# A change to a kernel

A Trainium2 kernel in Tile. Each change is traced through the code before it is run; then its result is given, and at the end why.

## The inputs

From the reference program:

~~~python
D_MODEL = 1024
BATCH = 1
SEQ = 2048
DEPTH = 1
N_META = 16
D_SSD = D_MODEL
SSD_HEAD_DIM = 64
SSD_HEADS = D_SSD // SSD_HEAD_DIM
SSD_GROUPS = 4
SSD_STATE = 128
SSD_CONV_K = 4
SSD_CHUNK = 128
SSD_CONV_DIM = D_SSD + 2 * SSD_GROUPS * SSD_STATE
GLA_HEADS = 4
GLA_DK = D_MODEL // 2
GLA_DV = D_MODEL
GLA_HEAD_K = GLA_DK // GLA_HEADS
GLA_HEAD_V = GLA_DV // GLA_HEADS
GLA_GATE_RANK = 16
GLA_GATE_TEMP = 16.0
GLA_CHUNK = 64
N_BRANCH = 2
D_BRANCH = D_MODEL
IN_WIDTHS = (
    D_SSD,
    SSD_CONV_DIM,
    SSD_HEADS,
    GLA_DK,
    GLA_DK,
    GLA_DV,
    GLA_DV,
    GLA_GATE_RANK,
    N_BRANCH * D_MODEL,
)
N_IN = sum(IN_WIDTHS)
EPS = 1e-6
kernel_name = "hybrid_ssd_gla_gated_merge"
_drawn_inputs = setup_inputs
def setup_inputs(seed: int = 0) -> dict:
    key = jax.random.key(seed)
    ks = jax.random.split(key, 16)
    f32 = jnp.float32
    nrm = jax.random.normal
    x = nrm(ks[0], (BATCH, SEQ, D_MODEL), f32)
    meta_tokens = nrm(ks[1], (N_META, D_MODEL), f32)
    norm_w = 1.0 + 0.02 * nrm(ks[2], (DEPTH, D_MODEL), f32)
    w_in = nrm(ks[3], (DEPTH, D_MODEL, N_IN), f32) * D_MODEL ** -0.5
    conv_w = nrm(ks[4], (DEPTH, SSD_CONV_K, SSD_CONV_DIM), f32) * SSD_CONV_K ** -0.5
    conv_b = 0.02 * nrm(ks[5], (DEPTH, SSD_CONV_DIM), f32)
    dt_init = jnp.exp(jax.random.uniform(ks[6], (DEPTH, SSD_HEADS), f32,
                                         minval=math.log(1e-3), maxval=math.log(1e-1)))
    dt_bias = dt_init + jnp.log(-jnp.expm1(-dt_init))
    a_log = jnp.log(jax.random.uniform(ks[7], (DEPTH, SSD_HEADS), f32, minval=1.0, maxval=16.0))
    d_skip = 1.0 + 0.1 * nrm(ks[8], (DEPTH, SSD_HEADS), f32)
    ssd_norm_w = 1.0 + 0.02 * nrm(ks[9], (DEPTH, D_SSD), f32)
    gla_gate_w2 = nrm(ks[10], (DEPTH, GLA_GATE_RANK, GLA_DK), f32) * GLA_GATE_RANK ** -0.5
    gla_gate_b = 0.5 * nrm(ks[11], (DEPTH, GLA_DK), f32)
    gla_norm_w = 1.0 + 0.02 * nrm(ks[12], (DEPTH, GLA_HEAD_V), f32)
    w_branch = nrm(ks[13], (DEPTH, N_BRANCH, D_BRANCH, D_MODEL), f32) * D_BRANCH ** -0.5
    w_out = nrm(ks[14], (DEPTH, D_MODEL, D_MODEL), f32) * D_MODEL ** -0.5
    final_norm_w = 1.0 + 0.02 * nrm(ks[15], (D_MODEL,), f32)
    return {"x": x, "meta_tokens": meta_tokens, "norm_w": norm_w, "w_in": w_in,
            "conv_w": conv_w, "conv_b": conv_b, "dt_bias": dt_bias, "a_log": a_log,
            "d_skip": d_skip, "ssd_norm_w": ssd_norm_w, "gla_gate_w2": gla_gate_w2,
            "gla_gate_b": gla_gate_b, "gla_norm_w": gla_norm_w, "w_branch": w_branch,
            "w_out": w_out, "final_norm_w": final_norm_w}
def setup_inputs(seed=0):
    import zlib
    import numpy as np
    out = dict(_drawn_inputs(seed))
    spreads = {}
    factors = {'norm_w': 3.013,
     'conv_b': 19.448,
     'ssd_norm_w': 200.0,
     'gla_norm_w': 106.192,
     'final_norm_w': 23.433,
     'd_skip': 62.073}
    for name, (base, spread) in spreads.items():
        noise = np.random.default_rng([zlib.crc32(name.encode()), seed]).standard_normal(out[name].shape)
        drawn = base * np.exp(spread * noise) if base else spread * noise
        out[name] = __import__('jax').numpy.asarray(drawn.astype(out[name].dtype))
    for name, factor in factors.items():
        out[name] = (out[name] * factor).astype(out[name].dtype)
    return out
~~~

## The kernel

This version passes the check below. Parts that the changes do not touch are left out, as marked.

~~~python
from contextlib import ExitStack
import concourse.bass as bass
import concourse.tile as tile
from concourse import mybir
from concourse._compat import with_exitstack
F32 = mybir.dt.float32
F32R = mybir.dt.float32r
BF16 = mybir.dt.bfloat16
U8 = mybir.dt.uint8
AF = mybir.ActivationFunctionType
ALU = mybir.AluOpType
P = 128
D = 1024
KT = 8
META = 16
BLK = 512
NCH = BLK // P
SG = 4
GH = 4
NH = 16
EPS = 1e-6
NWR = 3
NSQ = 5
NT4 = 5
NACT = 8
NC1 = 8
NAS = 6
LATE_G = 2
LEVELS = (64, 32, 16, 8, 4, 2)
NMSK = len(LEVELS) + 1
QSCALE = 128.0 ** -0.5
ITEMP = 1.0 / 16.0
T_SSD = 0
T_GLA = 16
T_GATE = 32
@with_exitstack
def trunk_kernel(ctx: ExitStack, tc: tile.TileContext, xm, xmt, w_feat, w_tok, w_zm, w_br, w_o,
                 cf32, cmsk, pvec, fnw, hvec, gw2, out):
    nc = tc.nc
    seq = xm.shape[0] - META
    nblk = seq // BLK
    cnt = [0]
    def mk(pool, shape, dt, tag, **kw):
        cnt[0] += 1
        return pool.tile(shape, dt, tag=tag, name=f"{tag}_{cnt[0]}", **kw)
    base = ctx.enter_context(tc.tile_pool(name="base", bufs=1))
    wdram = ctx.enter_context(tc.tile_pool(name="wdram", bufs=1, space=bass.MemoryType.DRAM))
    dpool = ctx.enter_context(tc.tile_pool(name="dpool", bufs=2, space=bass.MemoryType.DRAM))
    mhalf = base.tile([P, 4], F32, name="mhalf")
    nc.vector.memset(mhalf, -0.5)
    def left(name):
        return wdram.tile([P, BLK], F32, tag=name, name=name, bufs=1)
    u_left = [[left(f"u_{b}_{kt}") for kt in range(KT)] for b in range(nblk)]
    y_left = [[[left(f"y{n}_{b}_{kt}") for kt in range(KT)] for b in range(nblk)] for n in range(2)]
    HB = BLK // 2
    UNIT = 2 * BLK
    nsb = seq // UNIT
    def make_sums(pool, tag, nb, braw, sums, j, c, store):
        cs = slice(c * HB, (c + 1) * HB)
        pair = [mk(pool, [P, 512], F32, tag, bufs=nb).rearrange("p (i c) -> p i c", i=2) for _ in range(2)]
        for r, (k, t) in zip((t[:, i] for t in pair for i in range(2)), ((0, 1), (0, 0), (1, 1), (1, 0))):
            nc.sync.dma_start(r, braw(4 * k + j, t)[:, cs])
        yield
        (b12, b11), (b22, b21) = [(t[:, 0], t[:, 1]) for t in pair]
        for o, x, y in ((b11, b12, b11), (b12, b22, b12), (b22, b22, b11), (b21, b21, b22)):
            nc.gpsimd.tensor_tensor(o, x, y, op=ALU.subtract)
        yield
        for dst, src in zip(sums, pair):
            store.dma_start(dst[j][:, :, cs], src)
    def new_sums(name):
        return [[wdram.tile([P, 2, BLK], F32, tag=f"{name}_t{i}_{j}", name=f"{name}_t{i}_{j}", bufs=1)
                 for j in range(4)] for i in range(2)]
    def braw_u(s):
        return lambda k, t: u_left[2 * s + t][k]
    def braw_y(n, s):
        return lambda k, t: y_left[n][2 * s + t][k]
    def braw_o(k, t):
        return w_o[t, :, k * BLK:(k + 1) * BLK]
# ... lines 79 to 82 left out
    late = []
# ... lines 84 to 91 left out
    ueven = ctx.enter_context(tc.tile_pool(name="ueven", bufs=KT))
    inputs = ctx.enter_context(ExitStack())
    spool = inputs.enter_context(tc.tile_pool(name="spool", bufs=2))
    uodd = inputs.enter_context(tc.tile_pool(name="uodd", bufs=KT))
    wpool = inputs.enter_context(tc.tile_pool(name="wpool", bufs=3))
    first = ctx.enter_context(ExitStack())
    def pool1(name, bufs):
        return first.enter_context(tc.tile_pool(name=name, bufs=bufs, side="right"))
    bpool, wk, sm, const = pool1("bpool", 1), pool1("wk", 2), pool1("sm", 4), pool1("const", 1)
    pj = ctx.enter_context(tc.tile_pool(name="pj", bufs=3, space=bass.MemoryType.PSUM))
    pt = ctx.enter_context(tc.tile_pool(name="pt", bufs=3, space=bass.MemoryType.PSUM))
    pc = ctx.enter_context(tc.tile_pool(name="pc", bufs=2, space=bass.MemoryType.PSUM))
    def bank(pool, tag):
        return mk(pool, [P, 512], F32, tag)
    cst = const.tile([P, 4, P], F32, name="cst")
# ... lines 107 to 109 left out
    pv = const.tile([P, 118], F32, name="pv")
# ... lines 111 to 117 left out
    ones_r = const.tile([P, P], F32R, name="ones_r")
# ... lines 119 to 122 left out
    s_ssd = const.tile([P, SG, 256], F32, name="s_ssd")
    s_gla = const.tile([P, GH, 256], F32, name="s_gla")
    tails = const.tile([P, 16, 3], F32, name="tails")
    nc.vector.memset(tails, 0.0)
    kept, unsaved = {}, []
    def load_w(key, src):
# ... lines 129 to 132 left out
        else:
# ... lines 134 to 137 left out
            kept[key] = wdram.tile([P, 2, n], F32, tag="k_" + key, name="k_" + key, bufs=1)
# ... lines 139 to 141 left out
    def load_raw(src):
        raw = mk(wpool, [P, 512], F32, "wr", bufs=NWR)[:, :src.shape[-1]]
        nc.sync.dma_start(raw, src)
        return raw
    def save(n):
        while len(unsaved) > n:
            nc.sync.dma_start(*unsaved.pop(0))
    def accum(ps, stat, mov, first, last, **kw):
        (sh, sl), (mh, ml) = stat, mov
        nc.tensor.matmul(ps, sh, mh, start=first, stop=False, **kw)
        nc.tensor.matmul(ps, sh, ml, start=False, stop=False, **kw)
        nc.tensor.matmul(ps, sl, mh, start=False, stop=last, **kw)
    def proj_feat(key, src, segs, moving):
        pss = [bank(pj, "pj") for _ in segs]
        for half in range(2):
            h, lo = load_w(f"{key}_{half}", src[:, half * 512:(half + 1) * 512])
            for k4 in range(4):
                kt = half * 4 + k4
                cs = slice(k4 * P, (k4 + 1) * P)
                for ps, (a, n) in zip(pss, segs):
                    accum(ps[:, :n], (h[:, cs], lo[:, cs]), moving(kt, a, n), kt == 0, kt == KT - 1)
        return pss
    def proj_tok(key, src, u, starts, banks, width=256, per=2, sub=None):
        nq = KT // per
        opened = set()
# ... lines 167 to 179 left out
    def halves_of(pool, tag):
        bks = [bank(pool, tag) for _ in range(2)]
        return bks, [(i // 2, bks[i // 2][:, i % 2 * 256:(i % 2 + 1) * 256]) for i in range(4)]
    def rstd_of(ssq, n, scale):
        r = mk(sm, [P, 4], F32, "rstd")
        nc.vector.tensor_scalar(r[:, :n], ssq, scale, EPS, op0=ALU.mult, op1=ALU.add)
        nc.gpsimd.tensor_tensor(r[:, :n], r[:, :n], mhalf[:, :n], op=ALU.pow)
        return r
    def split(h, lo, src):
        nc.scalar.activation(h, src, AF.Copy)
        nc.vector.tensor_tensor(lo, src, h.bitcast(F32), op=ALU.subtract)
    def u_tile(b):
        return mk(uodd, [P, 2, BLK], F32R, "uo") if b % 2 else mk(ueven, [P, 2, META + BLK], F32R, "ue")
    def load_u(b):
# ... lines 194 to 196 left out
        u = []
        def rows_load(r0, n, i=None):
            xt = mk(wk, [P, D], F32, "tok4", bufs=NT4) if i is None else mk(spool, [P, META + BLK], F32, "acc")[:, :BLK]
            nc.sync.dma_start(xt[:n], xm[r0:r0 + n, :] if i is None else xm[r0:r0 + n, i * BLK:(i + 1) * BLK])
            return xt
        def rstd_rows(ss, n):
            r = mk(sm, [P, 1], F32, "rs1")
            nc.vector.tensor_scalar(r[:n], ss[:n], 1.0 / D, EPS, op0=ALU.mult, op1=ALU.add)
            nc.gpsimd.tensor_tensor(r[:n], r[:n], mhalf[:n, 0:1], op=ALU.pow)
            return r
        def rows_rstd(r0, n, vector):
            ss = mk(sm, [P, 1], F32, "ss")
            xt = rows_load(r0, n)
            if vector:
                nc.vector.scalar_tensor_tensor(xt[:n], xt[:n], 1.0, xt[:n], op0=ALU.mult, op1=ALU.mult,
                                               accum_out=ss[:n])
            else:
                nc.scalar.activation(xt[:n], xt[:n], AF.Square, accum_out=ss[:n])
            return rstd_rows(ss, n)
# ... lines 216 to 265 left out
    def fetch_u(b):
        next_u[b] = yield from load_u(b)
# ... lines 268 to 270 left out
    hv = const.tile([P, 2, NH], F32, name="hv")
    nc.sync.dma_start(hv, hvec)
    hcw = const.tile([P, 16, 4], F32, name="hcw")
    nc.vector.tensor_scalar(hcw, conv_w, 0.5, None, op0=ALU.mult)
    hcb = const.tile([P, 16], F32, name="hcb")
    nc.vector.tensor_scalar(hcb, conv_b, 0.5, None, op0=ALU.mult)
    hsw = const.tile([P, 8], F32, name="hsw")
    nc.vector.tensor_scalar(hsw, ssd_w, 0.5, None, op0=ALU.mult)
    hgw = const.tile([P, 2], F32, name="hgw")
    nc.vector.tensor_scalar(hgw, gla_w, 0.5, None, op0=ALU.mult)
    nega = const.tile([P, NH], F32, name="nega")
    nc.scalar.activation(nega, hv[:, 1], AF.Exp)
    nc.vector.tensor_scalar(nega, nega, -1.0, None, op0=ALU.mult)
    w2 = const.tile([48, 512], F32R, name="w2")
    msk = const.tile([P, NMSK, P], U8, name="msk")
    def late_constants():
        w2r = mk(wk, [P, META + BLK], F32, "act", bufs=NACT)[:48, :512]
        for i in range(3):
            nc.sync.dma_start(w2r[16 * i:16 * i + 16, :], gw2)
        nc.scalar.activation(w2, w2r, AF.Copy)
        nc.vector.tensor_tensor(w2[32:48], w2r[32:48], w2[32:48].bitcast(F32), op=ALU.subtract)
        mstg = mk(wk, [P, D], F32, "tok4", bufs=NT4)[:, :NMSK * P]
        nc.sync.dma_start(mstg, cmsk)
        nc.vector.tensor_copy(msk.rearrange("p l t -> p (l t)"), mstg)
# ... lines 295 to 317 left out
        def t80(tag):
            return mk(sm, [P, 5, NH], F32, tag, bufs=1)[:, :nck]
# ... lines 320 to 327 left out
        nc.scalar.activation(e, e, AF.Exp, scale=-1.0)
# ... lines 329 to 338 left out
        ps = bank(pt, "pt")
        nc.tensor.matmul(ps[:, :nck * NH], tri, x.rearrange("p c h -> p (c h)"), start=True, stop=True)
        nc.vector.tensor_copy(tkc[:, :nck].rearrange("p c h -> p (c h)"), ps[:, :nck * NH])
        ps = bank(pt, "pt")
# ... lines 343 to 354 left out
        ps = bank(pt, "pt")
# ... lines 356 to 407 left out
        for ps, dst in done:
# ... lines 409 to 432 left out
    def fetch_cb(o, g, c):
        cbs[g, c] = cb = mk(spool, [P, 4, P], F32, "cb", bufs=3)
        nc.scalar.dma_start(cb, o.cumd[4 * g:4 * g + 4, c * P:(c + 1) * P].unsqueeze(0).to_broadcast([P, 4, P]))
    def ssd_scan(o, g, feats, zs):
# ... lines 437 to 442 left out
        def hb(t, n):
            return t.unsqueeze(2).to_broadcast([n, 4, 64])
# ... lines 445 to 453 left out
        def meta_state():
            ps = bank(pc, "pc")
            nc.tensor.matmul(ps[:, :256], btm[:META], xw[:META].rearrange("p a c -> p (a c)"),
                             start=True, stop=True)
            nc.vector.tensor_copy(s_ssd[:, g], ps[:, :256])
# ... lines 459 to 466 left out
        ssq = mk(sm, [P, 4], F32, "ssq")
        held = {}
        def before(c):
# ... lines 470 to 484 left out
            bt = mk(wk, [P, P], F32, "bt")
            nc.scalar.activation(bt, ps[:, 256:384], AF.Copy)
            dm = mk(wk, [P, 4, P], F32, "sq", bufs=NSQ)
            for h in range(4):
                nc.scalar.activation(dm[:, h], cb[:, h], AF.Relu, scale=-1.0,
                                     bias=tkc[:, ci, 4 * g + h:4 * g + h + 1])
            nc.scalar.activation(dm, dm, AF.Exp, scale=-1.0)
            nc.vector.tensor_tensor(dm, dm, scm[:, c].unsqueeze(1).to_broadcast([P, 4, P]), op=ALU.mult)
            held[c] = xdt, xw, bt, dm
        def after(c):
            a = m0 + c * P
            ci = ci0 + c
            xdt, xw, bt, dm = held.pop(c)
            py = bank(pc, "pc")
            for h in range(4):
                nc.tensor.matmul(py[:, h * 64:(h + 1) * 64], dm[:, h], xdt[:, h], start=True, stop=True)
            nc.tensor.matmul(py[:, 256:512], cf[:, a:a + P], s_ssd[:, g], start=True, stop=True)
            pst = bank(pc, "pc")
            nc.tensor.matmul(pst[:, :256], bt, xw.rearrange("p a c -> p (a c)"), start=True, stop=True)
            sv = s_ssd[:, g].rearrange("p (h c) -> p h c", c=64)
            nc.gpsimd.tensor_tensor(sv, sv, hb(dec[:, ci, hs], P), op=ALU.mult)
            nc.vector.tensor_tensor(s_ssd[:, g], s_ssd[:, g], pst[:, :256], op=ALU.add)
            yo = mk(wk, [P, 4, 64], F32, "c1", bufs=NC1)
            nc.vector.tensor_tensor(yo, py[:, 256:512].rearrange("p (h c) -> p h c", c=64),
                                    hb(ecu[:, ci, hs], P), op=ALU.mult)
            yof = yo.rearrange("p a c -> p (a c)")
            nc.vector.tensor_tensor(yof, yof, py[:, 0:256], op=ALU.add)
            nc.vector.tensor_tensor(yof, yof, yt[:, c], op=ALU.add)
            nc.vector.tensor_tensor(yt[:, c], yof, zs[:, c], op=ALU.mult)
            jk = mk(wk, [P, 256], BF16, "junk", bufs=1)
            nc.scalar.activation(jk, yt[:, c], AF.Square, accum_out=ssq[:, c:c + 1])
        before(0)
        yield
# ... lines 518 to 525 left out
        yield
        r = rstd_of(ssq, 4, 1.0 / 1024)
        for c in range(NCH):
            nc.scalar.activation(yt[:, c], yt[:, c], AF.Identity, scale=r[:, c:c + 1])
        yield
        for j in range(2):
# ... lines 532 to 534 left out
            yo = mk(wk, [P, BLK], F32, "gg", bufs=4)
            nc.scalar.activation(yo, ps, AF.Identity, scale=hsw[:, 2 * g + j:2 * g + j + 1])
            nc.scalar.dma_start(y_left[0][o.b][2 * g + j], yo)
    def gla_proj(o, h):
# ... lines 539 to 541 left out
        ps, = proj_feat(f"g{t0}", w_feat[t0], o.segs_real, o.mov)
        nc.scalar.activation(qs[:, :BLK], ps, AF.Copy, scale=QSCALE)
        yield
        kf = mk(wk, [P, META + BLK], F32, "act", bufs=NACT)
        for ps, (a, n) in zip(proj_feat(f"g{t0 + 1}", w_feat[t0 + 1], o.segs_all, o.mov), o.segs_all):
# ... lines 547 to 549 left out
        vl = mk(wk, [P, NCH, 256], F32R, "tok4", bufs=NT4)
        vm = None
        pss, places = halves_of(pj, "pj")
        if m0:
            vm = mk(wk, [P, 256], F32, "c1", bufs=NC1)[:META]
            pv5 = bank(pt, "pt")
            places.append((2, pv5[:, :256]))
        yield from proj_tok(f"v{h}", w_tok[SG + h], o.u, o.starts + [0] * o.ci0, places)
        last, gs = o.b == nblk - 1 and h >= LATE_G, []
        if last:
            begin(gla_scan(o, h, qs, kf, (vh, vl), vm, gs, h == GH - 1))
        if m0:
            nc.scalar.activation(vm, pv5[:META, :256], AF.Copy)
        for r, ps in enumerate(pss):
            split(*[t[:, 2 * r:2 * r + 2].rearrange("p c f -> p (c f)") for t in (vh, vl)], ps)
        yield
        if last and h < GH - 1:
            late_g.append(gla_gates(o, h, gs))
            return
        for gen in late_g:
            yield from gen
        late_g.clear()
        yield from gla_gates(o, h, gs)
        if not last:
            begin(gla_scan(o, h, qs, kf, (vh, vl), vm, gs))
    late_g = []
    def gla_gates(o, h, gs):
        t0 = T_GLA + 4 * h
        for j in range(2):
            ps, = proj_feat(f"g{t0 + 2 + j}", w_feat[t0 + 2 + j], o.segs_real, o.mov)
            gg = mk(wk, [P, BLK], F32, "gg", bufs=4)
            nc.scalar.activation(gg, ps, AF.Tanh, scale=0.5)
            nc.vector.scalar_tensor_tensor(gg, gg, 1.0, ps, op0=ALU.add, op1=ALU.mult)
            gs.append(gg)
            yield
    def gla_scan(o, h, qs, kf, vt, vm, gs, last=False):
        m0, tt = o.m0, o.tt
        gf = o.g_all[:, h, :tt]
# ... lines 588 to 592 left out
        gl = mk(sm, [P, NCH + 1], F32, "gl")
        nc.scalar.activation(gl[:, :NCH], grc[:, :, P - 1], AF.Copy, scale=ITEMP)
        if m0:
            nc.scalar.activation(gl[:, NCH:], gf[:, META - 1:META], AF.Copy, scale=ITEMP)
            nc.scalar.activation(kd[:, :META], gf[:, :META], AF.Exp, scale=-ITEMP, bias=gl[:, NCH:])
        for c in range(NCH):
            cs = slice(m0 + c * P, m0 + (c + 1) * P)
            nc.scalar.activation(kd[:, cs], gf[:, cs], AF.Exp, scale=-ITEMP, bias=gl[:, c:c + 1])
        nc.vector.tensor_tensor(kd[:, :tt], kd[:, :tt], kf[:, :tt], op=ALU.mult)
        egl = mk(sm, [P, NCH], F32, "egl")
        nc.scalar.activation(egl, gl[:, :NCH], AF.Exp)
        qg = mk(wk, [P, META + BLK], F32, "act", bufs=NACT)[:, :BLK]
        nc.scalar.activation(qg, gr, AF.Exp, scale=ITEMP)
        nc.vector.tensor_tensor(qg, qg, q, op=ALU.mult)
        xa = mk(wk, [P, 2, P], F32, "c1", bufs=NC1)
        kqs = {}
        def level_in(half):
            nb = BLK // (2 * half)
            npc = P // (2 * half)
            def view(t):
                return t.rearrange("p (b two h) -> p b two h", two=2, h=half)
            def view5(t):
                return t.rearrange("p (r o b two h) -> p r o b two h", o=2, b=npc, two=2, h=half)
# ... lines 616 to 618 left out
            nc.vector.tensor_tensor(
                ex.rearrange("p (b s) -> p b s", s=2 * half), gr.rearrange("p (b s) -> p b s", s=2 * half),
                view(gr)[:, :, 0, half - 1:half].to_broadcast([P, nb, 2 * half]), op=ALU.subtract)
            nc.scalar.activation(ev[:, :, 0], ev[:, :, 0], AF.Exp, scale=-ITEMP)
            nc.scalar.activation(ev[:, :, 1], ev[:, :, 1], AF.Exp, scale=ITEMP)
            nc.vector.tensor_tensor(view(kq)[:, :, 0], ev[:, :, 0], view(k)[:, :, 0], op=ALU.mult)
            for i in range(2):
# ... lines 626 to 628 left out
        def level_out(half):
            kq = kqs.pop(half)
            ps = bank(pc, "pc")
            for r in range(2):
                nc.tensor.matmul(ps[:, r * P:(r + 1) * P], kq[:, 2 * r * P:(2 * r + 1) * P],
                                 kq[:, (2 * r + 1) * P:(2 * r + 2) * P], start=True, stop=True)
            pv2 = ps[:, :256].rearrange("p (r t) -> p r t", t=P)
            if half == 64:
                nc.scalar.activation(xa, pv2, AF.Copy)
            else:
                mi = msk[:, LEVELS.index(half)].unsqueeze(1).to_broadcast([P, 2, P])
                nc.vector.copy_predicated(xa, mi, pv2)
        level_in(64)
        yield
        if m0:
            ps = bank(pt, "pt")
            nc.tensor.transpose(ps[:META, :P], kd[:, :META], ident)
            btm = mk(wk, [P, P], F32, "bt")
            nc.scalar.activation(btm[:META], ps[:META, :P], AF.Copy)
        kdt = []
        def turn_keys():
            ps = bank(pt, "pt")
            for c in range(NCH):
                nc.tensor.transpose(ps[:, c * P:(c + 1) * P], kd[:, m0 + c * P:m0 + (c + 1) * P], ident)
            kdt.extend(mk(wk, [P, NCH, P], F32R, "kdt", bufs=2) for _ in range(2))
            split(*[t.rearrange("p c t -> p (c t)") for t in kdt], ps)
        if not last:
            turn_keys()
        level_in(32)
# ... lines 658 to 660 left out
        if m0:
            ps = bank(pc, "pc")
            nc.tensor.matmul(ps[:, :256], btm[:META], vm, start=True, stop=True)
            nc.vector.tensor_copy(s_gla[:, h], ps[:, :256])
        level_out(32)
# ... lines 666 to 672 left out
        def halves(t):
            return t.rearrange("p (r o b two) -> p r o b two", o=2, b=P // 2, two=2)
        pn = mk(wk, [P, 2, P // 2, 2], F32, "c1", bufs=NC1)
        for i in range(2):
            eo = pn[:, :, :, 1 - i]
            nc.vector.tensor_tensor(eo, halves(gr)[:, :, i, :, 1], halves(gr)[:, :, i, :, 0], op=ALU.subtract)
        nc.scalar.activation(pn, pn, AF.Exp, scale=ITEMP)
        for i in range(2):
            eo = pn[:, :, :, 1 - i]
# ... lines 682 to 686 left out
        for src, n, tg, nb in ((pn.rearrange("p r b o -> p (r b o)"), 256, "c1", NC1), (pd, BLK, "sq", NSQ)):
            hl = [mk(wk, [P, n], F32R, tg, bufs=nb) for _ in range(2)]
            split(*hl, src)
            parts.append((hl, n))
        yield
        level_out(2)
        sums_ = []
        for hl, n in parts:
            ps = bank(pt, "pt")
            for i in range(2):
                nc.tensor.matmul(ps[:, :n], ones_r, hl[i], start=i == 0, stop=i == 1)
            sums_.append(ps)
        nc.vector.copy_predicated(xa, msk[:, len(LEVELS)].unsqueeze(1).to_broadcast([P, 2, P]),
                                  sums_[0][:, :256].rearrange("p (r t) -> p r t", t=P))
        att = mk(wk, [P, NCH, P], F32, "sq", bufs=NSQ)
# ... lines 702 to 708 left out
        yield
        if last:
            turn_keys()
        ps = bank(pt, "pt")
# ... lines 713 to 715 left out
        def advance(c0):
            inc = bank(pc, "pc").rearrange("p (c f) -> p c f", c=2)
            for i in range(2):
                accum(inc[:, i], [t[:, c0 + i] for t in kdt], [t[:, c0 + i] for t in vt], True, True)
            for i in range(2):
                c = c0 + i
                states.append(mk(wk, [P, 256], F32, "c1", bufs=NC1) if c < NCH - 1 else s_gla[:, h])
                nc.vector.scalar_tensor_tensor(states[c + 1], states[c], egl[:, c:c + 1], inc[:, i],
                                               op0=ALU.mult, op1=ALU.add)
        states = [s_gla[:, h]]
        advance(0)
        yield
        ot = mk(wk, [P, NCH, 256], F32, "ot", bufs=1)
        ssq = mk(sm, [P, 4], F32, "ssq")
        for c0 in range(0, NCH, 2):
            two = range(c0, c0 + 2)
            po = bank(pc, "pc").rearrange("p (c f) -> p c f", c=2)
            for i, c in enumerate(two):
                nc.tensor.matmul(po[:, i], qg[:, c * P:(c + 1) * P], states[c], start=True, stop=False)
                accum(po[:, i], [t[:, c] for t in atp], [t[:, c] for t in vt], False, True)
            if c0 == 0:
                advance(2)
            nc.scalar.activation(ot[:, c0:c0 + 2], po, AF.Copy)
            for i, c in enumerate(two):
                jk = mk(wk, [P, 256], BF16, "junk", bufs=1)
                nc.scalar.activation(jk, po[:, i], AF.Square, accum_out=ssq[:, c:c + 1])
            yield
        r = rstd_of(ssq, 4, 1.0 / 256)
        for c in range(NCH):
            nc.scalar.activation(ot[:, c], ot[:, c], AF.Identity, scale=r[:, c:c + 1])
        yield
        for j in range(2):
# ... lines 748 to 755 left out
    def begin(gen):
        begun.append(gen)
    def step():
        running.extend(begun)
        begun.clear()
        for gen in list(running):
            if next(gen, running) is running:
                running.remove(gen)
    def beside_unit(key):
        for j in range(4):
            for c in range(2):
                yield from make_sums(wpool, "wr", NWR, *sums[key], j, c, nc.scalar)
                yield
    early_b = {}
    def first_b():
        loaded = []
        for n in range(KT + 1):
            if n < KT:
                raw = mk(wpool, [P, 512], F32, "wr", bufs=NWR)
                nc.sync.dma_start(raw, u_left[0][n])
                loaded.append(raw)
            if n:
                t = u_tile(0)[:, :, :BLK]
                split(t[:, 0], t[:, 1], loaded[n - 1])
                early_b[1 + (n - 1) // 4, (n - 1) % 4] = t
            yield
    ordered = ExitStack()
    ordered.enter_context(tc.manual_schedule(engines={mybir.EngineType.PE, mybir.EngineType.SP}))
    for b in range(nblk):
        o = new_block(b, next_u[b])
# ... lines 786 to 798 left out
    def pool2(name, bufs, **kw):
        return ctx.enter_context(tc.tile_pool(name=name, bufs=bufs, reuse_waits="tile", **kw))
    bpl = {6: pool2("bops6", 4)}
    rpl = pool2("raws", 1)
    apl = pool2("aops", 6)
    bt_raws = {"early": (rpl, "br0", 1)}
    g_left = [[left(f"g_{b}_{i}") for i in range(16)] for b in range(nblk)]
    p_left = [[left(f"p_{b}_{d}") for d in range(KT)] for b in range(nblk)]
    m_left = [[wdram.tile([P, 4, BLK], F32, tag=f"m_{b}_{j}", name=f"m_{b}_{j}", bufs=1) for j in range(2)]
              for b in range(nblk)]
    class Stage:
        def __init__(self, name, key, npairs, araw, fetch, use):
            self.name, self.npairs, self.araw, self.fetch, self.use = name, npairs, araw, fetch, use
            self.braw, self.sums = sums[key]
            self.b, self.braws, self.a, self.araws, self.ps, self.snap = {}, {}, {}, {}, {}, {}
        def load_b(self, p, j):
            src = {1: lambda j: self.braw(j, 0), 2: lambda j: self.braw(4 + j, 0), 3: lambda j: self.braw(4 + j, 1),
                   4: lambda j: self.sums[1][j][:, 1], 5: lambda j: self.sums[0][j][:, 1],
                   6: lambda j: self.sums[1][j][:, 0], 7: lambda j: self.sums[0][j][:, 0]}[p]
            pool, tag, nb = bt_raws.get("all") or bt_raws["early"]
            raw = self.braws[p, j] = mk(pool, [P, BLK], F32, tag, bufs=nb)
            nc.sync.dma_start(raw, src(j))
        def prep_b(self, p, j):
            raw = self.braws[p, j]
            t = u_tile(0)[:, :, :BLK] if p < 3 else mk(bpl[p], [P, 2, BLK], F32R, f"b{p}")
            nc.scalar.activation(t[:, 0], raw, AF.Copy)
            nc.vector.tensor_tensor(t[:, 1], raw, t[:, 0].bitcast(F32), op=ALU.subtract)
            self.b[p, j] = t
        def load_a(self, n):
            def raw(i, j):
                t = mk(rpl, [P, 4, P], F32, "ar", bufs=8)
                nc.sync.dma_start(t, self.araw(n, i, j))
                return t
            self.araws[n] = [raw(0, 0), raw(1, 0), raw(1, 1), raw(0, 1)]
            self.a[n] = {1: self.araws[n][0], 2: self.araws[n][3]}
        def sum_a(self, n):
            a11, a21, a22, a12 = self.araws.pop(n)
            s1, s2, s4 = [mk(rpl, [P, 4, P], F32, "as", bufs=NAS) for _ in range(3)]
            nc.gpsimd.tensor_tensor(s1, a21, a22, op=ALU.add)
            nc.gpsimd.tensor_tensor(s2, s1, a11, op=ALU.subtract)
            nc.gpsimd.tensor_tensor(a21, a11, a21, op=ALU.subtract)
            nc.gpsimd.tensor_tensor(s4, a12, s2, op=ALU.subtract)
            self.a[n].update({3: s4, 4: a22, 5: s1, 6: s2, 7: a21})
        def prep_a(self, n, p):
            src = self.a[n][p]
            t = mk(apl, [P, 2, 4, P], F32R, "a")
            nc.scalar.activation(t[:, 0], src, AF.Copy)
            latest[:] = [nc.vector.tensor_tensor(t[:, 1], src, t[:, 0].bitcast(F32), op=ALU.subtract)]
            self.a[n][p] = t
        def product(self, n, p, early=False):
            key, pool, tag = {1: ("a", pj, "pj"), 6: ("a",) * 3, 5: ("a",) * 3, 3: ("a",) * 3, 2: ("c", pc, "pc"),
                              7: ("b", pt, "pt"), 4: ("b",) * 3}[p]
            if p in (1, 2, 7):
                self.ps[n, key] = bank(pool, tag)
            ps = self.ps[n, key]
            a = self.a[n][p]
            for j in range(4):
                bt = self.b[p, j]
                accum(ps, (a[:, 0, j], a[:, 1, j]), (bt[:, 0], bt[:, 1]), p in (1, 2, 7) and j == 0, j == 3,
                      skip_group_check=True)
            if p in (1, 6, 5):
                if early and p == 6:
                    return
                self.snapshot(n, p, early)
            if p in DONE:
                key, sn = {2: ("c", 1), 5: ("b", 5), 4: ("b", 6), 3: ("a", None)}[p]
                self.use(n, *DONE[p], self.ps[n, key], self.snap.get((n, sn)))
        def snapshot(self, n, p, early=False):
            sn = (mk(rpl, [P, 4, P], F32, "as", bufs=NAS).rearrange("p k c -> p (k c)") if early
                  else mk(opl, [P, BLK], F32, "sn", bufs=6))
            nc.scalar.activation(sn, self.ps[n, "a"], AF.Copy)
            self.snap[n, p] = sn
    latest, later = [], []
    DONE = {2: (0, 0), 5: (1, 1), 4: (1, 0), 3: (0, 1)}
    stores = []
    def store(dst, src):
        stores.append((dst, src))
    def io():
        return mk(opl, [P, BLK], F32, "io", bufs=8)
    def total(ps, snap):
        if snap is None:
            return ps
        nc.vector.tensor_tensor(snap, snap, ps, op=ALU.add)
        return snap
    def gate_stage(s):
        def use(n, i, t, ps, snap):
            x = total(ps, snap)
            th = io() if snap is None else snap
            nc.scalar.activation(th, x, AF.Tanh, scale=0.5)
            store(g_left[2 * s + t][2 * n + i], th)
        return Stage(f"gate{s}", ("g", s), 8,
                     lambda n, i, j: w_feat[T_GATE + 2 * n + i, :, j * BLK:(j + 1) * BLK].rearrange(
                         "p (k c) -> p k c", c=P), lambda n, i, t: None, use)
    def branch_stage(s, nb):
        got = {}
        def fetch(n, i, t):
            d, b = 2 * n + i, 2 * s + t
            th = io()
            nc.sync.dma_start(th, g_left[b][nb * 8 + d])
            part = None
            if nb:
                part = io()
                nc.sync.dma_start(part, p_left[b][d])
            got[n, i, t] = th, part
        def use(n, i, t, ps, snap):
            d, b = 2 * n + i, 2 * s + t
            th, part = got.pop((n, i, t))
            x = total(ps, snap)
            nc.vector.scalar_tensor_tensor(th, th, 1.0, x, op0=ALU.add, op1=ALU.mult)
            if nb == 0:
                store(p_left[b][d], th)
            else:
                nc.vector.tensor_tensor(part, part, th, op=ALU.add)
                store(m_left[b][d // 4][:, d % 4], part)
        return Stage(f"br{nb}{s}", ("b", nb, s), 4,
                     lambda n, i, j: w_br[nb * 8 + 2 * n + i, :, j * BLK:(j + 1) * BLK].rearrange(
                         "p (k c) -> p k c", c=P), fetch, use)
    def out_stage():
        fns, res, ssq = [], {}, {}
        def last_row(n, i, t):
            return (n, i, t) == (seq // (2 * P) - 1, 0, 1)
        def fetch(n, i, t):
            r0 = (2 * n + i) * P
            r = res[n, i, t] = io()
            nc.sync.dma_start(r, xm[META + r0:META + r0 + P, t * BLK:(t + 1) * BLK])
            if t and len(fns) < 2:
                for hf in range(2):
                    fns.append(mk(opl, [P, BLK], F32, "br", bufs=5))
                    nc.sync.dma_start(fns[hf], fnw[:, hf * BLK:(hf + 1) * BLK].to_broadcast([P, BLK]))
        def use(n, i, t, ps, snap):
            r0 = (2 * n + i) * P
            r = res[n, i, t]
            if snap is not None:
                nc.vector.scalar_tensor_tensor(r, snap, 0.5, r, op0=ALU.mult, op1=ALU.add)
            latest[:] = [nc.vector.scalar_tensor_tensor(r, ps, 0.5, r, op0=ALU.mult, op1=ALU.add)]
            first = (n, i) not in ssq
            if first:
                ssq[n, i] = mk(spl, [P, 2], F32, "ssf")
            q = ssq[n, i]
            jk = mk(spl, [P, BLK], BF16, "junk", bufs=1)
            nc.scalar.activation(jk, r, AF.Square, accum_out=q[:, t:t + 1])
            if last_row(n, i, t):
                scale(n, i, t)
                finish(n, i, t)
        def scale(n, i, t):
            q = ssq[n, i]
            nc.vector.tensor_tensor(q[:, 0:1], q[:, 0:1], q[:, 1:2], op=ALU.add)
            nc.vector.tensor_scalar(q[:, 0:1], q[:, 0:1], 1.0 / D, EPS, op0=ALU.mult, op1=ALU.add)
            nc.gpsimd.tensor_tensor(q[:, 0:1], q[:, 0:1], mhalf[:, 0:1], op=ALU.pow)
        def finish(n, i, t):
            r0 = (2 * n + i) * P
            q = ssq[n, i][:, 0:1]
            if last_row(n, i, t):
                for hf in (1 - t, t):
                    o = res[n, i, hf]
                    nc.vector.tensor_tensor(o, o, fns[hf], op=ALU.mult)
                nc.scalar.activation(res[n, i, 1 - t], res[n, i, 1 - t], AF.Identity, scale=q)
                nc.vector.tensor_scalar(res[n, i, t], res[n, i, t], q, None, op0=ALU.mult)
            else:
                for hf in range(2):
                    o = res[n, i, hf]
                    nc.vector.scalar_tensor_tensor(o, o, q, fns[hf], op0=ALU.mult, op1=ALU.mult)
            for hf in (1 - t, t):
                store(out[r0:r0 + P, hf * BLK:(hf + 1) * BLK], res[n, i, hf])
        def behind(fn, *row):
            with tc.issue_after(latest[0].ins):
                fn(*row)
        for i, (n, p) in enumerate(out_order):
            row = n, *DONE.get(p, (0, 0))
            if p in (3, 4) and not last_row(*row):
                later.append((min(i + 1, len(out_order) - 1), lambda row=row: behind(scale, *row)))
                later.append((min(i + 3, len(out_order) - 1), lambda row=row: behind(finish, *row)))
        return Stage("out", ("o",), seq // (2 * P),
                     lambda n, i, j: m_left[(2 * n + i) // 4][j][:, :, (2 * n + i) % 4 * P:((2 * n + i) % 4 + 1) * P],
                     fetch, use)
    PS = (1, 2, 6, 7, 5, 3, 4)
    def pairs_of(npairs, last=False):
        return [(n + i, p) for n in range(0, npairs, 2)
                for p in (PS[:5] + (4, 3) if last and n == npairs - 2 else PS) for i in range(2)]
    out_order = pairs_of(seq // (2 * P), True)
    stages = []
    for s in range(nsb):
        stages += [gate_stage(s), branch_stage(s, 0), branch_stage(s, 1)]
    stages.append(out_stage())
    order, begins = [], []
    for st in stages:
        begins.append(len(order))
        order += [(st, *np) for np in (out_order if st is stages[-1] else pairs_of(st.npairs))]
    NEARLY = 6
    AHEAD, LOAD = 5, 9
    todo = {}
    def at(pos, fn):
        pos = max(pos, -1)
        todo.setdefault(int(pos // 1), []).append((pos, fn))
    def load_sum_a(st, n):
        st.load_a(n)
        st.sum_a(n)
    for i, (st, n, p) in enumerate(order):
        if p == 1 and i >= NEARLY:
            at(i - LOAD + (n % 2), lambda st=st, n=n: load_sum_a(st, n))
    for si, st in enumerate(stages):
        for q in range(0 if si else 12, 28):
            p, j = PS[q // 4], q % 4
            pos = begins[si] - 12 + 0.8 * q if si else {3: -0.5, 4: 5.5, 5: 6.5, 6: 8.5}[q // 4]
            at(pos - (4 if si else 0.1), lambda st=st, p=p, j=j: st.load_b(p, j))
            at(pos, lambda st=st, p=p, j=j: st.prep_b(p, j))
    for i, (st, n, p) in enumerate(order):
        if i >= NEARLY:
            at(i - AHEAD if i >= AHEAD + NEARLY else -0.95 + 0.1 * i, lambda st=st, n=n, p=p: st.prep_a(n, p))
        if p in DONE:
            at(i - 2, lambda st=st, n=n, p=p: st.fetch(n, *DONE[p]))
    for i, fn in later:
        at(begins[-1] + i, fn)
    for key, st in zip(late, (stages[0], stages[-4])):
        i, end = begins[stages.index(st)] + 9, begins[stages.index(st) + 1] - 16
        for j in range(4):
            for c in range(2):
                def begin_sums(key=key, j=j, c=c, pos=i + (end - i) * (2 * j + c) / 8):
                    def gen():
                        yield from make_sums(opl, "io", 8, *sums[key], j, c, nc.scalar)
                    g = gen()
                    for k in range(3):
                        at(pos + 2 * k, lambda: next(g, None))
                begin_sums()
    def run(i):
        for _, fn in sorted(todo.get(i, []), key=lambda e: e[0]):
            fn()
    def flush(due):
        for dst, src in due:
            nc.scalar.dma_start(dst, src)
    st = stages[0]
    st.b.update(early_b)
    def b_ops(j):
        st.load_b(6, j)
        st.prep_b(6, j)
    def early(n, p):
        st.product(n, p, True)
        flush(stores)
        stores.clear()
    between = {
        0: [lambda: st.load_a(0), lambda: st.load_a(1), lambda: st.load_b(6, 0)],
        1: [],
        2: [lambda: st.prep_a(0, 1), lambda: st.prep_a(1, 1)],
        3: [lambda: early(0, 1), lambda: st.prep_a(0, 2)],
        4: [lambda: st.sum_a(0), lambda: early(1, 1), lambda: st.prep_a(1, 2)],
        5: [lambda: early(0, 2), lambda: st.prep_b(6, 0), lambda: st.load_b(6, 1)],
        6: [lambda: early(1, 2), lambda: st.sum_a(1), lambda: st.prep_b(6, 1), lambda: st.load_b(6, 2)],
        7: [lambda: st.prep_a(0, 6), lambda: st.prep_b(6, 2), lambda: st.load_b(6, 3)],
        8: [lambda: st.prep_b(6, 3), lambda: early(0, 6), lambda: st.prep_a(1, 6)],
        9: [lambda: early(1, 6)],
    }
    k = 0
    while running or begun or k in between:
        for fn in between.get(k, []):
            fn()
        if running or begun:
            step()
        k += 1
    ordered.close()
    first.close()
    bpl.update({p: pool2(f"bops{p}", 4, side="right") for p in (7, 5, 3, 4)})
    opl, spl = pool2("outs", 1, side="right"), pool2("small", 4, side="right")
    bt_raws["all"] = opl, "br", 5
    for n in range(2):
        st.snapshot(n, 6)
    with tc.manual_schedule(engines={mybir.EngineType.SP}):
        run(-1)
        for i, (st, n, p) in enumerate(order):
            if i >= NEARLY:
                due, stores[:] = stores[:], []
                st.product(n, p)
                flush(due)
            run(i)
        for dst, src in stores:
            nc.sync.dma_start(dst, src)
def _layout(inputs):
    import numpy as np
    x = np.asarray(inputs["x"])[0]
    xm = np.concatenate([np.asarray(inputs["meta_tokens"]), x], axis=0)
    w_in = np.asarray(inputs["w_in"])[0]
    f = w_in.dtype
    def tiles(w, width):
        n = w.shape[1] // width
        t = w.reshape(KT, P, n, width).transpose(2, 1, 0, 3)
        return np.ascontiguousarray(t.reshape(n, P, KT * width))
    o_z, o_xs, o_b, o_c, o_dt = 0, 1024, 2048, 2560, 3072
    o_q, o_k, o_v, o_g, o_a, o_m = 3088, 3600, 4112, 5136, 6160, 6176
    def cols(o, n):
        return w_in[:, o:o + n]
    feat = []
    for g in range(SG):
        feat += [cols(o_xs + g * 256, 256), cols(o_b + g * P, P), cols(o_c + g * P, P)]
    for h in range(GH):
        feat += [cols(o_q + h * P, P), cols(o_k + h * P, P), cols(o_g + h * 256, 256)]
    feat += [cols(o_m, 2048)]
    w_zm = tiles(np.concatenate([cols(o_z, 256), cols(o_dt, 16), cols(o_a, 16)], axis=1), 288)[0]
    w_feat = tiles(np.concatenate(feat, axis=1), P)
    w_tok = tiles(np.concatenate([cols(o_z, 1024), cols(o_v, 1024)], axis=1), 256)
    wb = np.asarray(inputs["w_branch"])[0]
    w_br = np.concatenate([tiles(wb[0], P), tiles(wb[1], P)], axis=0)
    w_o = tiles(np.asarray(inputs["w_out"])[0], 512)
    idx = np.arange(P)
    cf32 = np.zeros((P, 4, P), f)
    cf32[:, 0] = np.eye(P)
    cf32[:, 1] = idx[None, :] >= idx[:, None]
    row, col = idx[:, None], idx[None, :]
    cf32[:, 2] = col > row
    cf32[:, 3] = col < row
    cmsk = np.zeros((P, NMSK, P), f)
    cmsk[:, 0] = np.eye(P)
    for i, h in enumerate(LEVELS + (1,)):
        if i:
            cmsk[:, i] = (row // (2 * h) == col // (2 * h)) & (row // h != col // h)
    def pcol(v):
        return v.reshape(-1, P).T
    cw = np.asarray(inputs["conv_w"])[0]
    cb = np.asarray(inputs["conv_b"])[0]
    order = []
    for g in range(SG):
        order += [2 * g, 2 * g + 1, 8 + g, 12 + g]
    cw_t = cw.reshape(4, 16, P)[:, order].transpose(2, 1, 0).reshape(P, 64)
    cb_t = cb.reshape(16, P)[order].T
    d_skip = np.broadcast_to(np.asarray(inputs["d_skip"])[0][None], (P, NH))
    pvec = np.concatenate([pcol(np.asarray(inputs["norm_w"])[0]), cw_t, cb_t,
                           pcol(np.asarray(inputs["ssd_norm_w"])[0]), pcol(np.asarray(inputs["gla_norm_w"])[0]),
                           pcol(np.asarray(inputs["gla_gate_b"])[0]), d_skip], axis=1)
    hvec = np.stack([np.asarray(inputs["dt_bias"])[0], np.asarray(inputs["a_log"])[0]])
    hvec = np.broadcast_to(hvec[None], (P, 2, NH))
    xmt = np.ascontiguousarray(xm.T.reshape(KT, P, -1).transpose(1, 0, 2))
    return {"xm": xm, "xmt": xmt, "w_feat": w_feat, "w_tok": w_tok, "w_zm": w_zm, "w_br": w_br, "w_o": w_o, "cf32": cf32, "cmsk": cmsk.reshape(P, -1),
            "pvec": pvec, "fnw": np.asarray(inputs["final_norm_w"])[None], "hvec": hvec,
            "gw2": np.asarray(inputs["gla_gate_w2"])[0]}
def kernel(**inputs):
    import numpy as _np
    import concourse.bacc as _bacc
    from concourse.bass_utils import run_bass_kernel_spmd as _run
    nc = _bacc.Bacc("TRN2", target_bir_lowering=False, num_devices=1)
    arrays, args = {}, []
    for name, a in _layout(inputs).items():
        a = _np.ascontiguousarray(a)
        arrays[f"in_{name}"] = a
        args.append(nc.dram_tensor(f"in_{name}", a.shape, mybir.dt.from_np(a.dtype), kind="ExternalInput").ap())
    shape = inputs["x"].shape
    args.append(nc.dram_tensor("out_h", shape[1:], F32, kind="ExternalOutput").ap())
    with tile.TileContext(nc, schedule_with_timeline_sim=True) as tc:
        trunk_kernel(tc, *args)
    r = _run(nc, [arrays], core_ids=[0])
    return r.results[0]["out_h"].reshape(shape)
~~~

## The check

Each version is built for the chip and then run in the instruction-level simulator with its race detector on. The run must end, and the outputs must be finite and agree with the reference within bounds. A version can fail by a data race, a semaphore race, a deadlock, NaN or inf, wrong values, a read of memory that it has not written, or a refusal by the build. The simulator fills memory that was never written with NaN and refuses most reads of bytes that still belong to an earlier tile. Tile gives a tile its slot at its first write; tiles of one tag take their slots in the order in which the code first writes them, while other ready work may be reordered; a deadlock over slots is found when the kernel is built.

## Change 1, to the kernel above

~~~diff
--- before.py
+++ after.py
@@ -852,6 +852,14 @@
                 self.ps[n, key] = bank(pool, tag)
             ps = self.ps[n, key]
             a = self.a[n][p]
+            if (self, n, p) == order[-1]:
+                for c in (slice(0, HB), slice(HB, BLK)):
+                    for j in range(4):
+                        bt = self.b[p, j]
+                        accum(ps[:, c], (a[:, 0, j], a[:, 1, j]), (bt[:, 0, c], bt[:, 1, c]), False, j == 3,
+                              skip_group_check=True)
+                    self.use(n, *DONE[p], ps, None, c)
+                return
             for j in range(4):
                 bt = self.b[p, j]
                 accum(ps, (a[:, 0, j], a[:, 1, j]), (bt[:, 0], bt[:, 1]), p in (1, 2, 7) and j == 0, j == 3,
@@ -868,7 +876,7 @@
                   else mk(opl, [P, BLK], F32, "sn", bufs=6))
             nc.scalar.activation(sn, self.ps[n, "a"], AF.Copy)
             self.snap[n, p] = sn
-    latest, later = [], []
+    latest, later, order = [], [], []
     DONE = {2: (0, 0), 5: (1, 1), 4: (1, 0), 3: (0, 1)}
     stores = []
     def store(dst, src):
@@ -914,9 +922,7 @@
                      lambda n, i, j: w_br[nb * 8 + 2 * n + i, :, j * BLK:(j + 1) * BLK].rearrange(
                          "p (k c) -> p k c", c=P), fetch, use)
     def out_stage():
-        fns, res, ssq = [], {}, {}
-        def last_row(n, i, t):
-            return (n, i, t) == (seq // (2 * P) - 1, 0, 1)
+        fns, res, ssq, at_once = [], {}, {}, []
         def fetch(n, i, t):
             r0 = (2 * n + i) * P
             r = res[n, i, t] = io()
@@ -925,49 +931,67 @@
                 for hf in range(2):
                     fns.append(mk(opl, [P, BLK], F32, "br", bufs=5))
                     nc.sync.dma_start(fns[hf], fnw[:, hf * BLK:(hf + 1) * BLK].to_broadcast([P, BLK]))
-        def use(n, i, t, ps, snap):
-            r0 = (2 * n + i) * P
+        def use(n, i, t, ps, snap, cols=None):
             r = res[n, i, t]
             if snap is not None:
                 nc.vector.scalar_tensor_tensor(r, snap, 0.5, r, op0=ALU.mult, op1=ALU.add)
-            latest[:] = [nc.vector.scalar_tensor_tensor(r, ps, 0.5, r, op0=ALU.mult, op1=ALU.add)]
             first = (n, i) not in ssq
             if first:
-                ssq[n, i] = mk(spl, [P, 2], F32, "ssf")
+                ssq[n, i] = mk(spl, [P, 3], F32, "ssf", bufs=8)
             q = ssq[n, i]
             jk = mk(spl, [P, BLK], BF16, "junk", bufs=1)
-            nc.scalar.activation(jk, r, AF.Square, accum_out=q[:, t:t + 1])
-            if last_row(n, i, t):
-                scale(n, i, t)
-                finish(n, i, t)
+            c = cols or slice(0, BLK)
+            k = t + (c.start > 0)
+            latest[:] = [nc.vector.scalar_tensor_tensor(r[:, c], ps[:, c], 0.5, r[:, c], op0=ALU.mult, op1=ALU.add)]
+            nc.scalar.activation(jk[:, c], r[:, c], AF.Square, accum_out=q[:, k:k + 1])
+            row = n, i, t
+            if row == at_once[-1] or (first and (n, i) in [w[:2] for w in at_once[1:]]):
+                if k < 2:
+                    nc.vector.tensor_tensor(r[:, c], r[:, c], fns[t][:, c], op=ALU.mult)
+                if k == 1:
+                    mean(q)
+                if k == 2:
+                    last = nc.vector.scalar_tensor_tensor(q[:, 0:1], q[:, 2:3], 1.0 / D, q[:, 0:1],
+                                                          op0=ALU.mult, op1=ALU.add)
+                    nc.gpsimd.tensor_tensor(q[:, 0:1], q[:, 0:1], mhalf[:, 0:1], op=ALU.pow)
+                    with tc.issue_after(last.ins):
+                        nc.vector.tensor_tensor(r[:, c], r[:, c], fns[t][:, c], op=ALU.mult)
+                    finish(*row)
+            elif row in at_once:
+                scale(*row)
+                finish(*row)
+        def mean(q):
+            nc.vector.tensor_tensor(q[:, 0:1], q[:, 0:1], q[:, 1:2], op=ALU.add)
+            nc.vector.tensor_scalar(q[:, 0:1], q[:, 0:1], 1.0 / D, EPS, op0=ALU.mult, op1=ALU.add)
         def scale(n, i, t):
             q = ssq[n, i]
-            nc.vector.tensor_tensor(q[:, 0:1], q[:, 0:1], q[:, 1:2], op=ALU.add)
-            nc.vector.tensor_scalar(q[:, 0:1], q[:, 0:1], 1.0 / D, EPS, op0=ALU.mult, op1=ALU.add)
+            mean(q)
             nc.gpsimd.tensor_tensor(q[:, 0:1], q[:, 0:1], mhalf[:, 0:1], op=ALU.pow)
         def finish(n, i, t):
             r0 = (2 * n + i) * P
             q = ssq[n, i][:, 0:1]
-            if last_row(n, i, t):
-                for hf in (1 - t, t):
-                    o = res[n, i, hf]
-                    nc.vector.tensor_tensor(o, o, fns[hf], op=ALU.mult)
-                nc.scalar.activation(res[n, i, 1 - t], res[n, i, 1 - t], AF.Identity, scale=q)
-                nc.vector.tensor_scalar(res[n, i, t], res[n, i, t], q, None, op0=ALU.mult)
+            early, late = res[n, i, 1 - t], res[n, i, t]
+            if (n, i, t) in at_once[1:]:
+                nc.scalar.activation(early, early, AF.Identity, scale=q)
+                if (n, i, t) == at_once[-1]:
+                    nc.vector.tensor_scalar(late, late, q, None, op0=ALU.mult)
+                else:
+                    nc.vector.scalar_tensor_tensor(late, late, q, fns[t], op0=ALU.mult, op1=ALU.mult)
             else:
-                for hf in range(2):
-                    o = res[n, i, hf]
-                    nc.vector.scalar_tensor_tensor(o, o, q, fns[hf], op0=ALU.mult, op1=ALU.mult)
-            for hf in (1 - t, t):
-                store(out[r0:r0 + P, hf * BLK:(hf + 1) * BLK], res[n, i, hf])
+                for o, fn in ((early, fns[1 - t]), (late, fns[t])):
+                    nc.vector.scalar_tensor_tensor(o, o, q, fn, op0=ALU.mult, op1=ALU.mult)
+            for hf, o in ((1 - t, early), (t, late)):
+                store(out[r0:r0 + P, hf * BLK:(hf + 1) * BLK], o)
         def behind(fn, *row):
             with tc.issue_after(latest[0].ins):
                 fn(*row)
         for i, (n, p) in enumerate(out_order):
             row = n, *DONE.get(p, (0, 0))
-            if p in (3, 4) and not last_row(*row):
-                later.append((min(i + 1, len(out_order) - 1), lambda row=row: behind(scale, *row)))
-                later.append((min(i + 3, len(out_order) - 1), lambda row=row: behind(finish, *row)))
+            if p in (3, 4) and i + 4 < len(out_order):
+                later.append((i + 1, lambda row=row: behind(scale, *row)))
+                later.append((i + 3, lambda row=row: behind(finish, *row)))
+            elif p in (3, 4):
+                at_once.append(row)
         return Stage("out", ("o",), seq // (2 * P),
                      lambda n, i, j: m_left[(2 * n + i) // 4][j][:, :, (2 * n + i) % 4 * P:((2 * n + i) % 4 + 1) * P],
                      fetch, use)
@@ -980,7 +1004,7 @@
     for s in range(nsb):
         stages += [gate_stage(s), branch_stage(s, 0), branch_stage(s, 1)]
     stages.append(out_stage())
-    order, begins = [], []
+    begins = []
     for st in stages:
         begins.append(len(order))
         order += [(st, *np) for np in (out_order if st is stages[-1] else pairs_of(st.npairs))]
@@ -1061,7 +1085,7 @@
     bt_raws["all"] = opl, "br", 5
     for n in range(2):
         st.snapshot(n, 6)
-    with tc.manual_schedule(engines={mybir.EngineType.SP}):
+    with tc.manual_schedule(engines={mybir.EngineType.PE, mybir.EngineType.SP}):
         run(-1)
         for i, (st, n, p) in enumerate(order):
             if i >= NEARLY:
~~~

### Trace

1. The diff, hunk by hunk.
- Hunk 1, `product`: the last entry of `order` runs as two column halves of 256, each 12 matmuls with `start=False` into `ps[:, c]` (tag "pj"), each followed by `use(..., c)`.
- Hunk 2: `order` is created earlier.
- Hunk 3: `last_row` goes, the list `at_once` comes.
- Hunk 4: `use` takes `cols`; "ssf" becomes [P,3] with `bufs=8`; `mean` is split from `scale`; `finish` has three branches; the `later` condition becomes `i + 4 < len(out_order)`.
- Hunk 5: `begins = []` alone.
- Hunk 6: the last `manual_schedule` also covers PE.

2. The order. seq = 2048, npairs = 8, `out_order` has 4×7×2 = 56 entries. The last group, n = 6, uses p = 1,2,6,7,5,4,3: indices 42/43 p1, 44/45 p2, 46/47 p6, 48/49 p7, 50/51 p5, 52 (6,4), 53 (7,4), 54 (6,3), 55 (7,3). `i + 4 < 56` holds for i ≤ 51, so with `DONE`, at_once = [(6,1,0), (7,1,0), (6,0,1), (7,0,1)]. The previous group's last p4 sits at 41, its `finish` at 44. `order` is extended in place by `+=` and is full before any `product` call; `order[-1]` = (out stage, 7, 3).

3. Row (6,1): tokens at n=6, i=1. At index 50, `use(6,1,1)`: first, but at_once[1:] prefixes are (7,1), (6,0), (7,0); (6,1,1) is not in at_once. Only q[:,1] is written. At index 52, `use(6,1,0)` writes q[:,0], takes `elif`, runs `scale` and `finish`. `finish` goes to the `else`: both halves get q × fns. Each weight is applied once.

4. Row (7,1). Index 51, t=1, first, prefix matches: k = 1 + False = 1. `k < 2` multiplies r by fns[1], after the Square has read r. Then:
`if k == 1: mean(q)`
Is this line meant only for the first half of the last product, and does anything keep it from firing here? The outer condition is `row == at_once[-1] or (first and ...)`; the second arm is true for (7,1,1). No inner test looks at `cols` or at `row`. So `mean(q)` runs at index 51, on a q freshly made by `mk(spl, [P, 3], F32, "ssf", bufs=8)`.

5. What `mean` reads: `tensor_tensor(q[:, 0:1], q[:, 0:1], q[:, 1:2], op=ALU.add)`. Who has written q[:,0] of this tile? The only write so far is `accum_out=q[:, k:k + 1]` with k = 1. Apart from the output of `mean` itself, column 0 is first written by the Square of `use(7,1,0)` at index 53, two products later in program order. The read of column 0 therefore precedes any write to it on every schedule.

6. What those bytes hold. "ssf" tiles are made at p2 and p5: four per group, in the order (n,0), (n+1,0), (n,1), (n+1,1). Tile 1 to 16 over four groups; ssq[7,1] is the 16th. With 8 slots the 16th tile needs a slot. Tiles of a group are released at about index +44 relative to the previous group, so few are live at once; whether Tile hands out a fresh slot or a freed one is not shown. With in-turn reuse, the 16th lands on the slot of the 8th, ssq[3,1], whose column 0 holds that row's rstd: bytes of an earlier tile, which the simulator refuses. With lowest-free reuse it also lands on a used slot. A fresh slot for the 16th of 16 tiles with 8 slots would need one kept unused throughout; `spl` opens on the right side after `first.close()`, so even then the bytes likely belong to a tile of the closed pools. Both paths are a read of memory not written under this tile.

7. Would the value matter afterwards? At index 53 the Square writes q[:,0] through `accum_out`; the first-time use of `accum_out` on fresh tiles elsewhere (`ss`, `ssq`) shows it sets the column rather than adding to old content. Then `elif row in at_once` runs `scale`: q0+q1, /D, +EPS, pow. `finish(7,1,0)` is in at_once[1:], not last: early = res[7,1,1], already × fns[1], gets q; late gets q × fns[0]. The outputs would be right; the stray `mean` harms only by its read.

8. Rows (6,0) and (7,0). Index 44/45, t=0, first, prefix matches: k=0, r × fns[0], no `mean`. Is `fns` filled? `fetch` fills it at the first t=1 fetch, p5 of n=0, index 8−2 = 6; done long before 44. Index 54, `use(6,0,1)`: not first, not last, `elif`: `scale`, then early = res[6,0,0] × q, late × q × fns[1]. Correct.

9. The last product, (7,3). First half: c = 0:256, k = 1, q[:,1] = sum over the half, `mean` reads q0 (written at index 45) and q1: (q0+q1)/D+EPS. `first` is False. Second half: c.start = 256, k = 2, q[:,2] written, q0 = q2/D + q0, pow, r[:,256:512] × fns[1], `finish`: early × q on ScalarE, late × q on VectorE. The Square reads r[:,c] before the weight multiply in program order, and Tile orders that write after the read. The sum covers 512+256+256 columns.

10. PSUM in hunk 1. Bank "a" was opened by p1 with `start` at j=0, all 512 columns written, so the written-bits are set; p6, p5 and now p3 add with `start=False`, and a half-width matmul adds on its 256 columns. The Trainium skill, "PSUM — Partial Sum Buffer", states that two engines on one bank and quadrant collide even at disjoint columns. VectorE reads `ps[:, 0:256]` while the second half writes 256:512 of the same tile; Tile serializes two engines on the same bank within a tensor, so the second half waits for the read. That read depends only on first-half matmuls and on `fetch` at index 53, so no cycle forms. The snapshot of p5 is read before p3 writes, by tile dependency.

11. Slots. "io" has 8: at index 52-55 the live tiles are res (6,0,0), (7,0,0), (6,1,1), (7,1,1), (6,1,0), (7,1,0), (6,0,1), (7,0,1): eight, and rows (6,1), (7,1) finish earlier than before. "junk" with `bufs=1` is only written. "ssf" grows to 8 × 12 bytes plus padding, small. The early `return` leaves the final stores in `stores`, flushed by the closing `nc.sync.dma_start` loop.

12. Hunk 6 pins PE to program order. Every `prep_a` sits 5 positions before its product and `prep_b` before its stage, so each matmul's inputs are issued earlier in program order; no printed line shows a product waiting on a later one. A slot cycle at build time is possible in principle, but none follows from the counts above.

13. Weighing. The arithmetic closes for all four `at_once` rows, and the PSUM split is ordered. One fault is certain on every schedule: `mean(q)` at index 51 reads q[:,0:1] of ssq[7,1] before it is written. The expected report is a read of unwritten or earlier-tile bytes, and a pass is left only if the read went unrefused, since column 0 is overwritten later.

Verdict before the run: it reads memory that it has not written, or goes out of bounds (chance of passing: 9 in 100).

### Result

The version read memory that it had not written, or went out of bounds.

~~~text
RuntimeError: Attempt to read data for sbuf tensor ssf_4434_24551 (id: 3551) accessed memory that's potentially conflicting with
  - ssf_4328_23907 (line 45, id: 3457)
~~~

## Trying a fix

Steps 4 to 6 found it: `ssf_4434_24551` (id 3551) fits ssq[7,1], read by `mean(q)` before column 0 is written, while `ssf_4328_23907` (id 3457, allocated at line 45) is the slot's earlier tile. The repair must confine `mean` to tiles whose first column is summed.

~~~diff
--- before.py
+++ after.py
@@ -949,5 +949,5 @@
                 if k < 2:
                     nc.vector.tensor_tensor(r[:, c], r[:, c], fns[t][:, c], op=ALU.mult)
-                if k == 1:
+                if k == 1 and not first:
                     mean(q)
                 if k == 2:
~~~

For row (7,1,1) `first` is true, so only the Square and the weight multiply remain; `scale` later reads both columns once written. For the last product's first half `first` is false, because ssq[7,0] was made at t=0, so `mean` still runs there. No tile or slot count changes. The remaining risk is a race or wrong values in the split last product, which the earlier refusal may have hidden; the traced arithmetic and ordering make that small. Chance of passing: 90 in 100.

The patched version passed the check.

The run confirms that row (7,1) was the only trouble the check saw; the patched version was not run on a chip. The patch cures the fault for the check and gives up no part of the change. In the forecast, "only the Square and the weight multiply remain" is false: two `scalar_tensor_tensor` updates of `r` run there as well. Whether the split product helps by itself was not tested.

## Why change 1 failed

The rule that decides it stands with the check: most reads of bytes that still belong to an earlier tile are refused, this one among them. Before the change the sum of the two columns stood only in `scale`, which ran after the row's second Square. On a chip the stray result would be overwritten by the next Square before `scale`, so the outputs would likely be right (not run).

On a chip. Only the checker objects to this; by the code and the pages no harm to the result on a chip follows (not run).

The trace in hindsight. Steps 4 and 5 decided it. Step 12 is false in two details. `pos = begins[si] - 12 + 0.8 * q` puts `prep_b` for p = 5, 3 and 4, and for p = 7 at j = 3, after the stage has begun, not before it, and products 6 to 10 of `order` take `prep_a` at `-0.95 + 0.1 * i`, not 5 positions ahead. Each still comes before its own product, so the step's conclusion holds. The message settles the doubt of step 6: the earlier owner is another "ssf" tile, so the slot was reused and not fresh; whether it was ssq[3,1] is not named. The patched version keeps the split PSUM halves, the 8 "io" slots and the PE schedule, which bears out the conclusions of steps 10 to 12 for the build and the simulator. Step 6 also misplaces the release of a group's tiles at "index +44 relative to the previous group": 44 is the index in the stage of the last `finish` of the group that begins at 28, so it comes 16 positions after that group's start. The fault in step 5 does not depend on it. Step 6 rested on a guess at the slot choice; step 12 closed on no printed cycle rather than on a line.

To carry over. When one branch is entered by two arms of an `or`, run each inner test (here `k == 1`) for every row that either arm admits, and check that each column of a new statistics tile read there has already been written under that tile.
